# A change to a kernel

A Trainium2 kernel in Tile for eight cores. Each change is traced through the code before it is run; then its result is given, and at the end why.

## The inputs

From the reference program:

~~~python
D_MODEL = 1024
BATCH = 1
SEQ = 512
DEPTH = 1
HEAD_DIM = 64
A_HEADS = 8
A_KV = 2
A_GROUP = A_HEADS // A_KV
A_WINDOW = 128
B_HEADS = 8
B_KV = 2
B_GROUP = B_HEADS // B_KV
CMP_LEN = 32
CMP_STRIDE = 16
CMP_HIDDEN = 256
SLC_LEN = 64
SLC_TOPK = 16
B_WINDOW = 512
Q_BLOCK = 128
REL_BUCKETS = 32
REL_MAX_EXACT = 16
REL_MAX_DIST = 128
PEER_HEADS = 8
PEER_KEYS = 128
PEER_EXPERTS = PEER_KEYS * PEER_KEYS
PEER_QDIM = 256
PEER_HALF = PEER_QDIM // 2
PEER_TOPK = 16
PEER_CHUNK = 128
PLE_DIM = 256
EPS = 1e-6
A_QW = A_HEADS * HEAD_DIM
A_KVW = A_KV * HEAD_DIM
B_QW = B_HEADS * HEAD_DIM
B_KVW = B_KV * HEAD_DIM
IN_SPLIT_SIZES = (A_QW, A_KVW, A_KVW, B_QW, B_KVW, B_KVW, B_KVW, B_KVW, B_KVW, B_KVW, 3 * B_HEADS, 2 * D_MODEL)
IN_COLS = sum(IN_SPLIT_SIZES)
kernel_name = "hybrid_swa_nsa_peer_block"
_drawn_inputs = setup_float32
def setup_float32(seed: int = 0) -> dict:
    key = jax.random.key(0)
    ks = jax.random.split(key, 32)
    f32 = jnp.float32
    def nrm(k, shape, scale):
        return jax.random.normal(k, shape, f32) * scale
    L, D = DEPTH, D_MODEL
    return {
        'x': nrm(ks[0], (BATCH, SEQ, D), 1.0),
        'p': nrm(ks[1], (DEPTH, BATCH, SEQ, PLE_DIM), 1.0),
        'g_mix': 1.0 + nrm(ks[2], (L, D), 0.05),
        'w_in': nrm(ks[3], (L, D, IN_COLS), D ** -0.5),
        'a_sink': nrm(ks[4], (L, A_KV, A_GROUP), 0.5),
        'rel_bias': nrm(ks[5], (REL_BUCKETS, A_HEADS + B_HEADS), 0.5),
        'cmp_pos': nrm(ks[6], (L, CMP_LEN, HEAD_DIM), 0.1),
        'cmp_k_w1': nrm(ks[7], (L, CMP_LEN * HEAD_DIM, CMP_HIDDEN), (CMP_LEN * HEAD_DIM) ** -0.5),
        'cmp_k_w2': nrm(ks[8], (L, CMP_HIDDEN, HEAD_DIM), CMP_HIDDEN ** -0.5),
        'cmp_v_w1': nrm(ks[9], (L, CMP_LEN * HEAD_DIM, CMP_HIDDEN), (CMP_LEN * HEAD_DIM) ** -0.5),
        'cmp_v_w2': nrm(ks[10], (L, CMP_HIDDEN, HEAD_DIM), CMP_HIDDEN ** -0.5),
        'w_up_a': nrm(ks[11], (L, A_QW, D), A_QW ** -0.5),
        'w_up_b': nrm(ks[12], (L, B_QW, D), B_QW ** -0.5),
        'w_o': nrm(ks[13], (L, D, D), D ** -0.5),
        'g_ffn': 1.0 + nrm(ks[14], (L, D), 0.05),
        'peer_wq': nrm(ks[15], (L, D, PEER_HEADS * PEER_QDIM), D ** -0.5),
        'peer_k1': nrm(ks[16], (L, PEER_KEYS, PEER_HALF), PEER_HALF ** -0.5),
        'peer_k2': nrm(ks[17], (L, PEER_KEYS, PEER_HALF), PEER_HALF ** -0.5),
        'peer_u': nrm(ks[18], (L, PEER_EXPERTS, D), D ** -0.5),
        'peer_v': nrm(ks[19], (L, PEER_EXPERTS, D), 0.5),
        'g_ple': 1.0 + nrm(ks[20], (L, D), 0.05),
        'w_ple_gate': nrm(ks[21], (L, D, D), D ** -0.5),
        'w_ple': nrm(ks[22], (L, PLE_DIM, D), PLE_DIM ** -0.5),
        'g_final': 1.0 + nrm(ks[23], (D,), 0.05),
    }
def setup_float32(seed=0):
    import zlib
    import numpy as np
    out = dict(_drawn_inputs(seed))
    spreads = {}
    factors = {'a_sink': 6.374, 'g_ple': 6.548}
    for name, (base, spread) in spreads.items():
        noise = np.random.default_rng([zlib.crc32(name.encode()), seed]).standard_normal(out[name].shape)
        drawn = base * np.exp(spread * noise) if base else spread * noise
        out[name] = __import__('jax').numpy.asarray(drawn.astype(out[name].dtype))
    for name, factor in factors.items():
        out[name] = (out[name] * factor).astype(out[name].dtype)
    return out
def setup_inputs():
    return {k: jnp.asarray(v).astype(jnp.bfloat16) for k, v in setup_float32(0).items()}
~~~

## The kernel

This version passes the check below. Parts that the changes do not touch are left out, as marked.

~~~python
import numpy as np
import ml_dtypes
import concourse.bass as bass
import concourse.tile as tile
from concourse import mybir
from concourse.kernels.custom_comms.mesh import tile_mesh_einops_device
F32 = mybir.dt.float32
BF = mybir.dt.bfloat16
FH = mybir.dt.float16
I32 = mybir.dt.int32
ACT = mybir.ActivationFunctionType
ALU = mybir.AluOpType
AX = mybir.AxisListType
CORES = ("core_a", "core_b", "hbm")
GROUPS = [list(range(8))]
NEG = -1.0e30
EPS = 1e-6
BUCKET_START = [16, 19, 21, 24, 27, 31, 35, 40, 46, 52, 59, 67, 77, 87, 99, 113]
def input_shard_spec():
    return {
        "p": (None, None, CORES, None),
        "a_sink": (None, "core_a", ("core_b", "hbm")),
        "peer_u": (None, CORES, None),
        "peer_v": (None, CORES, None),
        "peer_wq": (None, None, CORES),
    }
def _bucket_of(d):
    if d < 16:
        return d
    return 15 + sum(1 for s in BUCKET_START if d >= s)
def _bias_select():
    sel = np.zeros((33, 2, 384), np.float32)
    for m in range(384):
        d = 255 - m
        if d >= 0:
            b = _bucket_of(d)
            sel[b, 0, m] = 1.0
            if d < 128:
                sel[b, 1, m] = 1.0
            else:
                sel[32, 1, m] = NEG
        else:
            sel[32, 0, m] = NEG
            sel[32, 1, m] = NEG
    return sel.astype(ml_dtypes.bfloat16)
def kernel(tc, ins, outs):
# ... lines 47 to 52 left out
    def kp(ap, p=128):
        return ap.rearrange("(c p) n -> p c n", p=p)
    E = mybir.EngineType
    SYNC = mybir.DependencyInfo(mybir.DependencyClass.Sync, mybir.DependencyReason.DATA)
# ... lines 57 to 62 left out
    ):
        def mm_tile(shape, name):
            return ps.tile(shape, F32, name=name, tag="mm", bufs=3)
        def tp_tile(shape, name, dt=BF):
            return ps.tile(shape, dt, name=name, tag="tp", bufs=3)
        def sm_tile(shape, name):
            return ps.tile(shape, F32, name=name, tag="sm", bufs=2)
        def after(ins, dep):
            tc.add_manual_dep(ins.ins, dep.ins.name, SYNC, reason="keep the DMA queue short")
        bulk = []
        def ld(out_, in_, gate=None, depth=None):
            ins = nc.sync.dma_start(out=out_, in_=in_)
            if depth is not None and len(bulk) >= depth:
                after(ins, bulk[-depth])
            if gate is not None:
                after(ins, gate)
            bulk.append(ins)
            return ins
        rel = con.tile([32, 16], BF, name="rel")
        sel_d = nc.inline_tensor(_bias_select(), name="bias_select")
        sel = con.tile([33, 2, 384], BF, name="sel", tag="c_g")
        grow = con.tile([32, 128], BF, name="grow")
        x_sb = big.tile([128, 4, 1024], BF, name="x_sb", tag="t8a")
        for n in range(4):
            ld(x_sb[:, n, :], x[n * 128:(n + 1) * 128, :])
            if n == 1:
                nc.sync.dma_start(out=grow[0:8, :], in_=ins["g_mix"][0].rearrange("(c p) -> c p", p=128))
        nc.sync.dma_start(out=rel[:], in_=ins["rel_bias"][:, :])
        nc.sync.dma_start(out=sel[:], in_=sel_d[:])
        wz = big.tile([128, 8, 920], BF, name="wz", tag="t16d")
        def wcol(dst, src, n):
            ld(wz[:, :, dst:dst + n], kp(w_in[:, bass.ds(src, n)]))
        wcol(0, pid * 64, 64)
        wcol(64, pid * 64 + 768, 64)
# ... lines 97 to 105 left out
        w1 = big.tile([128, 2, 16, 256], BF, name="w1", tag="t16a")
# ... lines 107 to 109 left out
        w2 = con.tile([128, 2, 2, 64], BF, name="w2")
# ... lines 111 to 113 left out
        uT = big.tile([128, 16, 8, 128], BF, name="uT")
        us = {}
        ub = big.tile([128, 8, 1024], BF, name="ub", tag="t16e")
        def load_u(e, gate=None):
            us[e] = ub[:, e - 8, :] if e >= 8 else wk.tile([128, 1024], BF, name=f"us{e}", tag="us", bufs=8)[:]
            ld(us[e], u_d[e * 128:(e + 1) * 128, :], depth=3, gate=gate)
        def tr_u(e, eng):
            ups = tp_tile([128, 8, 128], f"ups{e}")
            for c in range(8):
                nc.tensor.transpose(ups[:, c, :], us[e][:, c * 128:(c + 1) * 128], ident[:])
            if eng == "a":
                nc.scalar.copy(uT[:, e], ups[:])
            else:
                nc.vector.tensor_copy(uT[:, e], ups[:])
# ... lines 128 to 133 left out
        wup = big.tile([128, 8, 1024], BF, name="wup", tag="t16b")
# ... lines 135 to 137 left out
        wo = big.tile([128, 8, 1024], BF, name="wo", tag="t16c")
# ... lines 139 to 142 left out
        eps = con.tile([128, 1], F32, name="eps")
        nc.vector.memset(eps[:], EPS)
        junk = con.tile([128, 1], F32, name="junk")
        def preload(func):
            nc.scalar.activation(junk[:], eps[:], func)
        preload(ACT.Sqrt)
        ones = con.tile([128, 512], BF, name="ones")
        nc.vector.memset(ones[:], 1.0)
        def warm_up(n):
            wps = ps.tile([128, 512], F32, name="wps", tag="sm", bufs=2)
            for _ in range(n):
                nc.tensor.matmul(wps[:], lhsT=ones[:, 0:128], rhs=ones[:], start=True, stop=True)
        zl = con.tile([128, 128], BF, name="zl")
        nc.vector.memset(zl[:], 0.0)
        warm_up(9)
        ident = con.tile([128, 128], BF, name="ident")
        nc.vector.memset(ident[:], 1.0)
        nc.gpsimd.affine_select(out=ident[:], in_=ident[:], pattern=[[-1, 128]], compare_op=ALU.is_equal,
                                fill=0.0, base=0, channel_multiplier=1)
        cmask = con.tile([128, 4, 32], BF, name="cmask")
        nc.vector.memset(cmask[:], 0.0)
        nc.gpsimd.affine_select(out=cmask[:], in_=cmask[:], pattern=[[128, 4], [-16, 32]], compare_op=ALU.is_ge,
                                fill=NEG, base=-31, channel_multiplier=1)
        nc.gpsimd.memset(cmask[:, :, 31:32], -1.0e29)
        iota_i = con.tile([128, 128], I32, name="iota_i")
        nc.gpsimd.iota(iota_i[:], pattern=[[1, 128]], base=0, channel_multiplier=0)
        for j, nm in ((1, "g_ffn"), (2, "g_ple")):
            nc.gpsimd.dma_start(out=grow[8 * j:8 * j + 8, :], in_=ins[nm][0].rearrange("(c p) -> c p", p=128))
        nc.gpsimd.dma_start(out=grow[24:32, :], in_=ins["g_final"][:].rearrange("(c p) -> c p", p=128))
        idh = con.tile([128, 128], FH, name="idh")
        nc.vector.tensor_copy(idh[:], ident[:])
        idf = con.tile([128, 128], F32, name="idf")
        nc.vector.tensor_copy(idf[:], ident[:])
        id2 = con.tile([128, 64], FH, name="id2")
        nc.vector.tensor_add(id2[:], ident[:, 0:64], ident[:, 64:128])
        pos_sb = con.tile([32, 64], BF, name="pos_sb")
        nc.gpsimd.dma_start(out=pos_sb[:], in_=ins["cmp_pos"][0])
        sink1 = con.tile([128, 1], BF, name="sink1")
        nc.gpsimd.dma_start(out=sink1[:], in_=ins["a_sink"][0].to_broadcast((128, 1)))
        bA = con.tile([128, 257], BF, name="bA")
        bB = con.tile([128, 512], BF, name="bB")
        def bias_tiles():
            tabb = con.tile([33, 2, 128], BF, name="tabb")
            nc.vector.memset(tabb[32:33], 1.0)
            nc.scalar.copy(tabb[0:32, 0, :], rel[:, bass.ds(pid, 1)].to_broadcast((32, 128)))
            nc.scalar.copy(tabb[0:32, 1, :], rel[:, bass.ds(pid + 8, 1)].to_broadcast((32, 128)))
            for j in (1, 0):
                eps_ps = sm_tile([128, 384], f"eps_ps{j}")
                nc.tensor.matmul(eps_ps[:], lhsT=tabb[:, j, :], rhs=sel[:, 1 - j, :], start=True, stop=True)
                er = con.tile([128, 384], BF, name=f"erow{j}", tag=f"c_h{j}")
                nc.scalar.copy(er[:], eps_ps[:])
                scr = nc.dram_tensor(f"bias_scr{j}", [128, 384], BF, kind="Internal")
# ... lines 195 to 201 left out
        kk = con.tile([128, 2, 128], BF, name="kk")
        xo = con.tile([64, 1024], BF, name="xo", tag="c_d")
        p_sb = con.tile([64, 256], BF, name="p_sb")
        hT = big.tile([128, 8, 512], FH, name="hT", tag="t8b")
        ssq = con.tile([128, 4], F32, name="ssq")
        rstd = con.tile([128, 4], F32, name="rstd")
        xps = {}
        def x_evac(n):
            nc.vector.tensor_tensor(out=hT[:, :, n * 128:(n + 1) * 128], in0=xps[n][:],
                                    in1=gmix[:].unsqueeze(2).to_broadcast((128, 8, 128)), op=ALU.mult)
        for n in range(4):
            xsq = wk.tile([128, 1024], BF, name="xsq", tag="k2", bufs=4)
            nc.scalar.activation(xsq[:], x_sb[:, n, :], ACT.Square, accum_out=ssq[:, n:n + 1])
            nc.scalar.activation(rstd[:, n:n + 1], ssq[:, n:n + 1], ACT.Sqrt, bias=eps[:], scale=1.0 / 1024)
        def proj_into(pz, c0, m, t0, t1):
            for c in range(8):
                nc.tensor.matmul(pz[:, t0:t1], lhsT=wz[:, c, c0:c0 + m], rhs=hT[:, c, t0:t1], start=(c == 0), stop=(c == 7))
# ... lines 219 to 222 left out
        gmix = con.tile([128, 8], F32, name="gmix")
        for n in range(4):
            nc.vector.reciprocal(rstd[:, n:n + 1], rstd[:, n:n + 1])
            xn = wk.tile([128, 1024], FH, name="xn", tag="k2", bufs=4)
# ... lines 227 to 246 left out
        def proj(c0, m, halves=1):
            pz = mm_tile([m, 512], f"pz{c0}")
            proj_into(pz, c0, m, 0, 512)
            return pz
        qT = con.tile([128, 512], FH, name="qT", tag="c_a")
        kT = con.tile([128, 512], FH, name="kT", tag="c_e")
        kwT = con.tile([128, 512], FH, name="kwT", tag="c_f")
        vcT = con.tile([64, 512], FH, name="vcT")
        cin = con.tile([128, 2, 16, 31], FH, name="cin", tag="c_b")
        vnat = con.tile([128, 4, 192], FH, name="vnat", tag="c_i")
        eg = con.tile([128, 4, 3], F32, name="eg")
        osn = con.tile([128, 8, 64], FH, name="osn")
        PTc = con.tile([31, 4, 128], FH, name="PTc")
        vc = con.tile([31, 64], FH, name="vc")
        kcT = con.tile([128, 31], FH, name="kcT")
        mx = con.tile([128, 4, 3], F32, name="mx")
        den = con.tile([128, 4, 3], F32, name="den")
        def geo(i):
            nk = (i + 1) * 128
            k0 = max(i - 1, 0) * 128
            return nk, k0, nk - k0
        PP = big.tile([128, 8064], FH, name="PP", tag="t16f")
# ... lines 269 to 277 left out
        def fill_cmp(j, src):
            for l2 in range(2):
                v = src.rearrange("d (b l2) -> d b l2", l2=2)[:, :, l2]
                for lh in range(2):
                    vv = v[:, lh * 8:lh * 8 + 31 * 8].rearrange("d (b l) -> d l b", l=8)
                    nc.gpsimd.tensor_tensor(
                        out=cin[l2 * 64:(l2 + 1) * 64, j, lh * 8:(lh + 1) * 8, :], in0=vv,
                        in1=posT[:, lh * 8:(lh + 1) * 8, l2:l2 + 1].to_broadcast((64, 8, 31)), op=ALU.add)
        def score(i, b):
            nk, k0, na = geo(i)
            qs = slice(i * 128, (i + 1) * 128)
            P = Pt[i]
            o, w, bias, q_, k_, kn = (
                (0, nk, bB[:, 512 - nk:512], qT[64:128, qs], kT[64:128, 0:nk], nk),
                (nk, nk, bB[:, 512 - nk:512], qT[64:128, qs], kwT[64:128, 0:nk], nk),
                (2 * nk, na + 1, bA[:, 256 - na:257], qT[0:64, qs], kT[0:64, k0:nk], na),
            )[b]
            s_ = tp_tile([128, w], f"s{i}_{b}", F32) if b == 2 else mm_tile([128, w], f"s{i}_{b}")
            nc.tensor.matmul(s_[:], lhsT=ident[:], rhs=bias, start=True, stop=False, skip_group_check=True)
            nc.tensor.matmul(s_[:, 0:kn], lhsT=q_, rhs=k_, start=False, stop=True, skip_group_check=True)
            nc.vector.tensor_reduce(mx[:, i, b:b + 1], s_[:], axis=AX.X, op=ALU.max, negate=True)
            nc.scalar.activation(P[:, o:o + w], s_[:], ACT.Exp, bias=mx[:, i, b:b + 1], accum_out=den[:, i, b:b + 1])
        def scale_p(i):
            nk, k0, na = geo(i)
            P = Pt[i]
            nc.vector.tensor_mul(den[:, i, 0:2], den[:, i, 0:2], eg[:, i, 1:3])
            nc.vector.reciprocal(den[:, i], den[:, i])
            for b, o, w in ((0, 0, nk), (1, nk, nk), (2, 2 * nk, na)):
                nc.vector.tensor_scalar_mul(P[:, o:o + w], P[:, o:o + w], den[:, i, b:b + 1])
        def trans(i):
            nk, k0, na = geo(i)
            nb = (2 * nk + na) // 128
            P, PT = Pt[i], PTt[i]
            for b0 in range(0, nb, 8):
                n_ = min(8, nb - b0)
                pt = tp_tile([128, n_, 128], f"pt{i}_{b0}", FH)
                for b in range(n_):
                    nc.tensor.transpose(pt[:, b, :], P[:, (b0 + b) * 128:(b0 + b + 1) * 128], idh[:])
                h_ = max(n_ // 2, 1)
                nc.vector.tensor_copy(PT[:, b0:b0 + h_, :], pt[:, 0:h_, :])
                if n_ > h_:
                    nc.scalar.copy(PT[:, b0 + h_:b0 + n_, :], pt[:, h_:n_, :])
        def pv_(i):
            nk, k0, na = geo(i)
            PT, n = PTt[i], i + 1
            def acc(rows, lhsT, rhs):
                nc.tensor.matmul(ops[rows, i, :], lhsT=lhsT, rhs=rhs, start=False, stop=False, skip_group_check=True)
            for kb in range(na // 128):
                acc(slice(0, 64), vnat[:, k0 // 128 + kb, 0:64], PT[:, 2 * n + kb, :])
            for kb in range(n):
                acc(slice(64, 128), vnat[:, kb, 64:128], PT[:, kb, :])
                acc(slice(64, 128), vnat[:, kb, 128:192], PT[:, n + kb, :])
        proj_into(pk_, 128, 128, 0, 256)
        proj_into(pq_, 0, 128, 256, 512)
        proj_into(pk_, 128, 128, 256, 512)
        nc.scalar.mul(qT[:], pq_[:], 0.125)
        nc.scalar.copy(kT[:], pk_[:])
        posps = tp_tile([64, 32], "posps")
        nc.tensor.transpose(posps[:], pos_sb[:], ident[0:32, 0:32])
        posT = con.tile([64, 16, 2], F32, name="posT")
        nc.vector.tensor_copy(posT[:], posps[:].rearrange("p (a b) -> p a b", b=2))
# ... lines 339 to 353 left out
        def values(n):
            pv = sm_tile([128, 192], f"pv{n}")
            for c in range(8):
                nc.tensor.matmul(pv[:], lhsT=hT[:, c, n * 128:(n + 1) * 128], rhs=wz[:, c, 448:640],
                                 start=(c == 0), stop=(c == 7))
            nc.scalar.copy(vnat[:, n, :], pv[:])
        mgs = con.tile([128, 8, 2, 64], FH, name="mgs", tag="c_c")
        def merge_gate(j):
            pm = proj(664 + 128 * j, 128)
            em = wk.tile([128, 512], FH, name="em", tag="k2", bufs=4)
            nc.scalar.activation(em[:], pm[:], ACT.Tanh, scale=0.5)
            nc.vector.tensor_scalar(mgs[:, :, j, :], em[:].rearrange("p (s t) -> p s t", s=8), 0.5, 0.5, op0=ALU.mult, op1=ALU.add)
# ... lines 366 to 380 left out
        hv = con.tile([128, 4, 31], F32, name="hv")
        nc.vector.tensor_copy(hv[:], hps[:].rearrange("p a b c -> p (a b) c")[:, :, 0:31])
        h2_ = con.tile([128, 4, 31], F32, name="h2_")
# ... lines 384 to 388 left out
        hid = con.tile([128, 4, 31], FH, name="hid")
# ... lines 390 to 398 left out
        nc.scalar.mul(kcT[64:128, :], kvc[64:128, 0, 0:31], 0.5)
        nc.scalar.mul(vc[:], kvc[0:31, 1, :], 0.5)
        score(1, 2)
        score(1, 1)
        values(2)
        sc_ = sm_tile([128, 4, 32], "sc_")
        nc.tensor.matmul(sc_[:], lhsT=ident[:], rhs=cmask[:], start=True, stop=False, skip_group_check=True)
        for i in range(4):
            nc.tensor.matmul(sc_[:, i, 0:31], lhsT=qT[64:128, i * 128:(i + 1) * 128], rhs=kcT[64:128, :], start=False,
                             stop=(i == 3), skip_group_check=True)
        mxc = con.tile([128, 4], F32, name="mxc")
        dnc = con.tile([128, 4], F32, name="dnc")
        pcf = con.tile([128, 4, 32], F32, name="pcf")
        pch = con.tile([128, 4, 32], FH, name="pch")
        nc.vector.tensor_reduce(mxc[:], sc_[:], axis=AX.X, op=ALU.max)
        nc.vector.tensor_tensor(out=pcf[:], in0=sc_[:], in1=mxc[:].unsqueeze(2).to_broadcast((128, 4, 32)), op=ALU.subtract)
        nc.scalar.activation(pcf[:], pcf[:], ACT.Exp)
        trans(2)
        score(0, 0)
        score(0, 2)
        score(0, 1)
        scale_p(1)
        values(3)
        nc.vector.tensor_reduce(dnc[:], pcf[:], axis=AX.X, op=ALU.add)
        nc.vector.tensor_mul(dnc[:], dnc[:], eg[:, :, 0])
        nc.vector.reciprocal(dnc[:], dnc[:])
        nc.vector.tensor_tensor(out=pch[:], in0=pcf[:], in1=dnc[:].unsqueeze(2).to_broadcast((128, 4, 32)), op=ALU.mult)
        scale_p(0)
        trans(1)
        pct = tp_tile([31, 4, 128], "pct", FH)
        for i in range(4):
            nc.tensor.transpose(pct[:, i, :], pch[:, i, 0:31], idh[:])
        nc.vector.tensor_copy(PTc[:], pct[:])
        trans(0)
        ops = sm_tile([128, 4, 128], "ops")
        ops_f = ops[:].rearrange("p i t -> p (i t)")
        nc.tensor.matmul(ops_f, lhsT=zl[:], rhs=ones[:], start=True, stop=False, skip_group_check=True)
        nc.tensor.matmul(ops_f[64:128], lhsT=vc[:], rhs=PTc[:].rearrange("p i t -> p (i t)"), start=False, stop=False, skip_group_check=True)
        for i in (3, 2, 1, 0):
            pv_(i)
        nc.vector.tensor_copy(osn[:, 0:4], ops[:, 0:2].rearrange("p i (s t) -> p (i s) t", s=2))
        nc.scalar.copy(osn[:, 4:8], ops[:, 2:4].rearrange("p i (s t) -> p (i s) t", s=2))
        orc = con.tile([128, 8, 64], FH, name="orc")
        tile_mesh_einops_device(tc, orc[:], osn[:], rearrange="R P S F -> S P R F", replica_groups=GROUPS)
        merge_gate(1)
        tr_u(0, "a")
        mgr = con.tile([128, 8, 2, 64], FH, name="mgr")
        f3 = "p s a t -> p s (a t)"
        tile_mesh_einops_device(tc, mgr[:].rearrange(f3), mgs[:].rearrange(f3), rearrange="R P S F -> S P R F",
                                replica_groups=GROUPS, stream="m")
        preload(ACT.Sqrt)
        gps3 = tp_tile([128, 32], "gps3")
        nc.tensor.transpose(gps3[:], grow[:], ident[0:32, 0:32])
        gT = con.tile([128, 32], F32, name="gT")
        nc.vector.tensor_copy(gT[:], gps3[:])
        gffn, gple, gfin = (gT[:, 8 * j:8 * j + 8] for j in (1, 2, 3))
        kkps = tp_tile([128, 2, 128], "kkps")
        for j in range(2):
            nc.tensor.transpose(kkps[:, j, :], kk[:, j, :], ident[:])
        kkT = con.tile([128, 2, 128], BF, name="kkT")
        nc.vector.tensor_copy(kkT[:], kkps[:])
        pps = tp_tile([128, 2, 64], "pps")
        for j in range(2):
            nc.tensor.transpose(pps[:, j, :], p_sb[:, j * 128:(j + 1) * 128], ident[0:64, 0:64])
        pT = con.tile([128, 2, 64], BF, name="pT")
        nc.vector.tensor_copy(pT[:], pps[:])
        tr_u(1, "v")
        x2p = mm_tile([128, 8, 64], "x2p")
        nc.tensor.matmul(x2p[:].rearrange("p c t -> p (c t)"), lhsT=zl[:], rhs=ones[:], start=True, stop=False, skip_group_check=True)
        for c in range(8):
            nc.tensor.matmul(x2p[:, c, :], lhsT=xo[:, c * 128:(c + 1) * 128], rhs=ident[0:64, 0:64], start=False, stop=False,
                             skip_group_check=True)
        mix = con.tile([128, 8, 64], FH, name="mix")
        for h in range(2):
# ... lines 473 to 483 left out
            mixa = wk.tile([128, 4, 64], F32, name="mixa", tag="k2", bufs=4)
            mixb = wk.tile([128, 4, 64], F32, name="mixb", tag="k2", bufs=4)
            nc.vector.tensor_mul(mixa[:], ya[:], mgr[:, cs, 0, :])
            nc.vector.tensor_mul(mixb[:], yb[:], mgr[:, cs, 1, :])
            nc.vector.tensor_add(mix[:, cs, :], mixa[:], mixb[:])
        wq = big.tile([128, 8, 256], BF, name="wq", tag="t16f")
        for c in range(2):
            ld(wq[:, 4 * c:4 * c + 4], kp(ins["peer_wq"][0][c * 512:(c + 1) * 512]), depth=3)
        for ks in (range(4), range(4, 8)):
            for c in range(8):
                for k in ks:
                    nc.tensor.matmul(x2p[:, c, :], lhsT=wo[:, k, c * 128:(c + 1) * 128], rhs=mix[:, k, :],
                                     start=False, stop=(k == 7), skip_group_check=True)
        def b3(ap2):
            return ap2.unsqueeze(1).to_broadcast((128, 8, 64))
        def gb(g, n=8):
            return g.unsqueeze(2).to_broadcast((128, n, 64))
        x2T = con.tile([128, 8, 64], F32, name="x2T")
        h2T = con.tile([128, 8, 64], FH, name="h2T")
        sq = wk.tile([128, 8, 64], BF, name="sq", tag="k2", bufs=4)
        xg = wk.tile([128, 8, 64], F32, name="xg", tag="k2", bufs=4)
        for cs in (slice(0, 4), slice(4, 8)):
            nc.scalar.activation(sq[:, cs], x2p[:, cs], ACT.Square)
            nc.vector.tensor_tensor(out=xg[:, cs], in0=x2p[:, cs], in1=gb(gffn[:, cs], 4), op=ALU.mult)
        tr_u(2, "a")
        st = sm_tile([128, 64], "st_ffn")
        for c in range(8):
            nc.tensor.matmul(st[:], lhsT=ones[:, 0:128], rhs=sq[:, c, :], start=(c == 0), stop=(c == 7))
        rs = wk.tile([128, 64], F32, name="rs")
        nc.scalar.activation(rs[:], st[:], ACT.Sqrt, bias=eps[:], scale=1.0 / 1024)
        nc.vector.reciprocal(rs[:], rs[:])
        h2_i = nc.vector.tensor_tensor(out=h2T[:], in0=xg[:], in1=b3(rs[:]), op=ALU.mult)
        for e in range(12, 16):
            load_u(e, gate=h2_i)
        nc.scalar.copy(x2T[:], x2p[:])
        preload(ACT.Gelu_apprx_tanh)
        hall = big.tile([128, 8, 8, 64], FH, name="hall", tag="t8a")
        tile_mesh_einops_device(tc, hall[:].rearrange("p r c t -> p r (c t)"), h2T[:].rearrange("p c t -> p (c t)"),
                                repeat="R P F -> S P R F", replica_groups=GROUPS)
        for e in range(3, 12):
            tr_u(e, "va"[e % 2])
        pq = con.tile([128, 2, 8, 64], FH, name="pq", tag="c_a")
        V = con.tile([128, 2, 4, 16], F32, name="V")
        for f in range(2):
# ... lines 528 to 530 left out
            qs = con.tile([128, 8, 64], FH, name=f"qs{f}", tag=("c_e", "c_f")[f])
            nc.vector.tensor_copy(qs[:], qp[:])
            tile_mesh_einops_device(tc, pq[:, f], qs[:], rearrange="R P S F -> S P R F", replica_groups=GROUPS, stream=f"q{f}")
        def route(f):
            sps = tp_tile([128, 4, 128], f"rs{f}", F32)
            for g4 in range(4):
                nc.tensor.matmul(sps[:, g4, :], lhsT=pq[:, f, 2 * g4:2 * g4 + 2, :].rearrange("p a t -> p (a t)"),
                                 rhs=kkT[:, f, :], start=True, stop=True)
            sp = wk.tile([128, 4, 128], F32, name=f"sp{f}", tag="k2", bufs=4)
            nc.vector.scalar_tensor_tensor(out=sp[:].bitcast(I32), in0=sps[:].bitcast(I32), scalar=-128,
                                           in1=iota_i[:].unsqueeze(1).to_broadcast((128, 4, 128)),
                                           op0=ALU.bitwise_and, op1=ALU.bitwise_or)
            sp2 = wk.tile([128, 4, 128], F32, name=f"sp2{f}", tag="k2", bufs=4)
# ... lines 544 to 550 left out
        iota_r = big.tile([128, 128, 16], FH, name="iota_r", tag="t8b")
        nc.gpsimd.tensor_copy(iota_r[:], iota_i[:].unsqueeze(2).to_broadcast((128, 128, 16)))
        act = big.tile([128, 16, 512], FH, name="act", tag="t16e")
        def act_e(e):
            ap_ = mm_tile([128, 8, 64], f"ap{e}")
            for c in range(8):
                a0 = nc.tensor.matmul(ap_[:], lhsT=uT[:, e, c, :], rhs=hall[:, :, c, :], start=(c == 0), stop=(c == 7))
            nc.scalar.activation(act[:, e, :], ap_[:].rearrange("p r t -> p (r t)"), ACT.Gelu_apprx_tanh)
            return a0
# ... lines 560 to 563 left out
        v_h = [big.tile([128, 8, 1024], BF, name=f"v{j}", tag=t) for j, t in ((0, "t16a"), (1, "t16c"))]
# ... lines 565 to 571 left out
        Ix = con.tile([128, 2, 4, 16], I32, name="Ix")
        nc.vector.tensor_scalar(Ix[:, 0], V[:, 0].bitcast(I32), 127, 7, op0=ALU.bitwise_and, op1=ALU.logical_shift_left)
        nc.vector.tensor_scalar(Ix[:, 1], V[:, 1].bitcast(I32), 127, None, op0=ALU.bitwise_and)
        cand = con.tile([128, 4, 54], F32, name="cand", tag="c_g")
        pay = con.tile([128, 4, 54], I32, name="pay", tag="c_h0")
# ... lines 577 to 586 left out
        SC = con.tile([128, 4, 16], F32, name="SC")
        SP = con.tile([128, 4, 16], F32, name="SP")
        def top16(dst, src, nm):
            c2 = wk.tile([128, 4, 54], F32, name=f"c2{nm}", tag="c2", bufs=1)
            for g4 in range(4):
                nc.vector.max(out=dst[:, g4, 0:8], in_=src[:, g4, :])
            for g4 in range(4):
                nc.vector.match_replace(out=c2[:, g4, :], in_to_replace=dst[:, g4, 0:8], in_values=src[:, g4, :], imm_value=-3.0e38)
            for g4 in range(4):
                nc.vector.max(out=dst[:, g4, 8:16], in_=c2[:, g4, :])
# ... lines 597 to 599 left out
        gd = con.tile([128, 4, 16], F32, name="gd")
        nc.vector.tensor_tensor(out=gd[:], in0=SC[:], in1=SC[:, :, 0:1].to_broadcast((128, 4, 16)), op=ALU.subtract)
        ge = con.tile([128, 4, 16], F32, name="ge")
# ... lines 603 to 610 left out
        i1i = con.tile([128, 4, 16], I32, name="i1i")
        i2i = con.tile([128, 4, 16], I32, name="i2i")
        nc.vector.tensor_scalar(i2i[:], SPi, 127, None, op0=ALU.bitwise_and)
        nc.vector.tensor_scalar(i1i[:], SPi, 0x3F80, 7, op0=ALU.bitwise_and, op1=ALU.logical_shift_right)
        gs = con.tile([128, 4], F32, name="gs")
        nc.vector.tensor_reduce(gs[:], ge[:], axis=AX.X, op=ALU.add)
        nc.vector.reciprocal(gs[:], gs[:])
        Xm = con.tile([128, 3, 2, 64], FH, name="Xm", tag="c_h1")
        nc.gpsimd.memset(Xm[:], 0.0)
        for hp in range(2):
# ... lines 621 to 623 left out
            nc.vector.tensor_copy(v4(1), i2i[pr])
            nc.vector.tensor_tensor(out=v4(2), in0=ge[pr], in1=gs[pr].unsqueeze(2).to_broadcast((64, 4, 16)), op=ALU.mult)
        tps = sm_tile([128, 3, 64], "tps")
        for q in range(3):
            nc.tensor.matmul(tps[:, q, :], lhsT=Xm[:, q].rearrange("p a b -> p (a b)"), rhs=id2[:], start=True, stop=True)
        T3 = con.tile([128, 3, 64], FH, name="T3", tag="c_i")
        nc.vector.tensor_copy(T3[:], tps[:])
        ohm = big.tile([128, 2, 2, 128, 16], FH, name="ohm", tag="t16d")
        Gs = big.tile([128, 4, 8, 16, 16], FH, name="Gs", tag="t16b")
        Gr = big.tile([128, 4, 8, 16, 16], FH, name="Gr", tag="t16f")
        f4 = "p s i t -> p s (i t)"
        def w_mult(e, q0, q1):
            a4 = act[:, e, :].rearrange("p (r q t) -> p r q t", r=8, q=4)[:, :, q0:q1, :]
            nc.vector.tensor_mul(a4, a4, Gr[:, q0:q1, :, e, :].rearrange("p q r t -> p r q t"))
        act_e(7)
        es = iter(range(8, 16))
        for q in range(4):
            oh = ohm[:, q % 2]
            tb = lambda k: T3[:, k, 16 * q:16 * q + 16].unsqueeze(1).to_broadcast((128, 128, 16))
            nc.vector.tensor_tensor(out=oh[:, 0], in0=iota_r[:], in1=tb(0), op=ALU.is_equal)
            nc.vector.tensor_tensor(out=oh[:, 0], in0=oh[:, 0], in1=tb(2), op=ALU.mult)
            nc.vector.tensor_tensor(out=oh[:, 1], in0=iota_r[:], in1=tb(1), op=ALU.is_equal)
            if q == 3:
                for e in range(14):
                    w_mult(e, 0, 2)
            for t4 in range(4):
                gp = sm_tile([128, 4, 128], f"gp{q}_{t4}")
                for tt in range(4):
                    t = t4 * 4 + tt
                    nc.tensor.matmul(gp[:, tt, :], lhsT=oh[:, 1, :, t], rhs=oh[:, 0, :, t], start=True, stop=True)
                g_out = Gs[:, q, :, :, t4 * 4:t4 * 4 + 4].rearrange("p s i t -> p (s i) t")
                if q == 3 and t4 % 2:
                    nc.vector.tensor_copy(g_out, gp[:].rearrange("p t i -> p i t"))
                else:
                    nc.scalar.copy(g_out, gp[:].rearrange("p t i -> p i t"))
                if t4 == 1:
                    act_e(next(es))
            tile_mesh_einops_device(tc, Gr[:, q].rearrange(f4), Gs[:, q].rearrange(f4), rearrange="R P S F -> S P R F", replica_groups=GROUPS)
            act_e(next(es))
        wple = big.tile([128, 2, 1024], BF, name="wple", tag="t8b")
        ld(wple[:], kp(ins["w_ple"][0]), depth=2)
        wg = big.tile([128, 8, 1024], BF, name="wg", tag="t16d")
        for e in (14, 15):
# ... lines 667 to 669 left out
        x3T = con.tile([128, 8, 64], F32, name="x3T", tag="c_b")
        g3 = con.tile([128, 8, 64], BF, name="g3", tag="c_e")
        sq3 = con.tile([128, 8, 64], BF, name="sq3", tag="c_f")
        snd_a = big.tile([128, 4096], FH, name="snd_a", tag="t16b")
        rcv_a = big.tile([128, 4096], FH, name="rcv_a", tag="t8a")
        snd_t, rcv_t, snds = [], [], {}
        for h, dcs in enumerate(((0, 1), (2, 3), (4, 5), (6,), (7,))):
            sl = slice(dcs[0] * 512, (dcs[-1] + 1) * 512)
            snd_t.append(snd_a[:, sl].rearrange("p (s d t) -> p s d t", s=8, t=64))
            rcv_t.append(rcv_a[:, sl].rearrange("p (r d t) -> p r d t", r=8, t=64))
            for d, dc in enumerate(dcs):
                snds[dc] = snd_t[h][:, :, d, :]
        sgp = tp_tile([128, 8, 64], "sgp", F32)
        st3 = tp_tile([128, 64], "st3", F32)
        zero = con.tile([128, 512], BF, name="zero", tag="c_a")
# ... lines 685 to 687 left out
        PIECES = ((0, 1), (2, 3), (4, 5), (6,), (7,))
        ops_ = {}
        def out_mm(dc, q0, q1):
            if dc not in ops_:
                ops_[dc] = mm_tile([128, 512], f"op{dc}")
            o4 = ops_[dc][:].rearrange("p (s q t) -> p s q t", s=8, q=4)[:, :, q0:q1, :]
            for e in range(16):
                a4 = act[:, e, :].rearrange("p (r q t) -> p r q t", r=8, q=4)[:, :, q0:q1, :]
                o0 = nc.tensor.matmul(o4, lhsT=v_h[e // 8][:, e % 8, dc * 128:(dc + 1) * 128], rhs=a4, start=(e == 0), stop=(e == 15))
            return o0
        def out_dc(dc, q0=0):
            o0 = out_mm(dc, q0, 4)
            op_ = ops_[dc]
            last_o.append(o0)
            o3 = op_[:].rearrange("p (s t) -> p s t", s=8)
            if dc % 2 == 0 or dc == 7:
                nc.vector.tensor_copy(snds[dc], o3)
            else:
                nc.scalar.copy(snds[dc], o3)
        def send(h):
            tile_mesh_einops_device(tc, rcv_t[h].rearrange("p r d t -> p r (d t)"), snd_t[h].rearrange("p s d t -> p s (d t)"),
                                    rearrange="R P S F -> S P R F", replica_groups=GROUPS)
        def sum_piece(h):
            n = len(PIECES[h])
            ks = slice(PIECES[h][0], PIECES[h][0] + n)
            sp_ = sm_tile([128, n, 64], f"xs{h}")
            for r in range(8):
                nc.tensor.matmul(sp_[:], lhsT=idh[:], rhs=rcv_t[h][:, r], start=(r == 0), stop=(r == 7))
            nc.vector.tensor_add(x3T[:, ks, :], sp_[:], x2T[:, ks, :])
            nc.scalar.activation(sq3[:, ks, :], x3T[:, ks, :], ACT.Square)
            nc.vector.tensor_tensor(out=g3[:, ks, :], in0=x3T[:, ks, :], in1=gb(gple[:, ks], n), op=ALU.mult)
        def gate_piece(h):
            for k in PIECES[h]:
                for c in range(8):
                    nc.tensor.matmul(sgp[:, c, :], lhsT=wg[:, k, c * 128:(c + 1) * 128], rhs=g3[:, k, :],
                                     start=False, stop=(k == 7), skip_group_check=True)
            for k in PIECES[h]:
                nc.tensor.matmul(st3[:], lhsT=ones[:, 0:128], rhs=sq3[:, k, :], start=(k == 0), stop=(k == 7), skip_group_check=True)
        out_mm(0, 0, 2)
        out_mm(1, 0, 2)
        out_dc(0, 2)
        for c in range(8):
            ld(wg[:, c:c + 1], kp(ins["w_ple_gate"][0][c * 128:(c + 1) * 128]), depth=2, gate=last_o[0])
        pwp = sm_tile([128, 8, 64], "pwp")
        for c in range(8):
            for k in range(2):
                nc.tensor.matmul(pwp[:, c, :], lhsT=wple[:, k, c * 128:(c + 1) * 128], rhs=pT[:, k, :], start=(k == 0), stop=(k == 1))
        pwT = con.tile([128, 8, 64], F32, name="pwT", tag="c_c")
        nc.scalar.mul(pwT[:], pwp[:], 0.5)
        preload(ACT.Sqrt)
        out_dc(1, 2)
        send(0)
# ... lines 740 to 753 left out
        send(4)
        gate_piece(2)
        sum_piece(3)
        gate_piece(3)
        sum_piece(4)
        gate_piece(4)
        rs3 = wk.tile([128, 64], F32, name="rs3", tag="rs")
        nc.scalar.activation(rs3[:], st3[:], ACT.Sqrt, bias=eps[:], scale=1.0 / 1024)
        preload(ACT.Tanh)
        nc.vector.reciprocal(rs3[:], rs3[:])
        x4T = wk.tile([128, 8, 64], F32, name="x4T", tag="k2", bufs=4)
        sg = wk.tile([128, 8, 64], F32, name="sg", tag="k2", bufs=4)
        sq4 = wk.tile([128, 8, 64], BF, name="sq4", tag="k2", bufs=4)
        yT = wk.tile([128, 8, 64], BF, name="yT", tag="k2", bufs=4)
        st4 = sm_tile([64, 1], "st4")
        hs = (slice(0, 4), slice(4, 8))
        for c in hs:
            nc.vector.tensor_tensor(out=sg[:, c], in0=sgp[:, c], in1=rs3[:].unsqueeze(1).to_broadcast((128, 4, 64)), op=ALU.mult)
            nc.scalar.activation(sg[:, c], sg[:, c], ACT.Tanh, scale=0.5)
        for c in hs:
            nc.vector.scalar_tensor_tensor(out=sg[:, c], in0=sg[:, c], scalar=1.0, in1=pwT[:, c], op0=ALU.add, op1=ALU.mult)
            nc.vector.tensor_add(x4T[:, c], sg[:, c], x3T[:, c])
            nc.scalar.activation(sq4[:, c], x4T[:, c], ACT.Square)
            nc.vector.tensor_tensor(out=yT[:, c], in0=x4T[:, c], in1=gb(gfin[:, c], 4), op=ALU.mult)
        preload(ACT.Sqrt)
        yps = [ps.tile([64, 4, 128], BF, name=f"yps{h}", tag="mm", bufs=3) for h in range(2)]
        for h in range(2):
            for c in range(4):
                nc.tensor.transpose(yps[h][:, c, :], yT[:, 4 * h + c, :], ident[:])
        for c in range(8):
            nc.tensor.matmul(st4[:], lhsT=sq4[:, c, :], rhs=ones[:, 0:1], start=(c == 0), stop=(c == 7))
        rs4 = wk.tile([64, 1], F32, name="rs4")
        nc.scalar.activation(rs4[:], st4[:], ACT.Sqrt, bias=eps[0:64], scale=1.0 / 1024)
        nc.vector.reciprocal(rs4[:], rs4[:])
        yo = con.tile([64, 1024], BF, name="yo", tag="c_d")
        yall = big.tile([64, 2, 8, 512], BF, name="yall", tag="t16b")
        for h in range(2):
            yh = yo[:, h * 512:(h + 1) * 512]
            if h == 0:
                nc.vector.tensor_scalar_mul(yh, yps[h][:].rearrange("p c d -> p (c d)"), rs4[:])
            else:
                nc.scalar.mul(yh, yps[h][:].rearrange("p c d -> p (c d)"), rs4[:])
            tile_mesh_einops_device(tc, yall[:, h], yh, repeat="R P F -> S P R F", replica_groups=GROUPS, stream=f"y{h}")
            nc.sync.dma_start(out=out[0].rearrange("(r t) d -> t r d", r=8)[:, :, h * 512:(h + 1) * 512], in_=yall[:, h])
~~~

## The check

Each version is built for the chip and then run in the instruction-level simulator with its race detector on. The run must end, and the outputs must be finite and agree with the reference within bounds. A version can fail by a data race, a semaphore race, a deadlock, NaN or inf, wrong values, a read of memory that it has not written, or a refusal by the build. The simulator fills memory that was never written with NaN and refuses most reads of bytes that still belong to an earlier tile. Tile gives a tile its slot at its first write; tiles of one tag take their slots in the order in which the code first writes them, while other ready work may be reordered; a deadlock over slots is found when the kernel is built.

## Change 1, to the kernel above

~~~diff
--- before.py
+++ after.py
@@ -81,7 +81,7 @@
         rel = con.tile([32, 16], BF, name="rel")
         sel_d = nc.inline_tensor(_bias_select(), name="bias_select")
         sel = con.tile([33, 2, 384], BF, name="sel", tag="c_g")
-        grow = con.tile([32, 128], BF, name="grow")
+        grow = con.tile([24, 128], BF, name="grow")
         x_sb = big.tile([128, 4, 1024], BF, name="x_sb", tag="t8a")
         for n in range(4):
             ld(x_sb[:, n, :], x[n * 128:(n + 1) * 128, :])
@@ -168,7 +168,6 @@
         nc.gpsimd.iota(iota_i[:], pattern=[[1, 128]], base=0, channel_multiplier=0)
         for j, nm in ((1, "g_ffn"), (2, "g_ple")):
             nc.gpsimd.dma_start(out=grow[8 * j:8 * j + 8, :], in_=ins[nm][0].rearrange("(c p) -> c p", p=128))
-        nc.gpsimd.dma_start(out=grow[24:32, :], in_=ins["g_final"][:].rearrange("(c p) -> c p", p=128))
         idh = con.tile([128, 128], FH, name="idh")
         nc.vector.tensor_copy(idh[:], ident[:])
         idf = con.tile([128, 128], F32, name="idf")
@@ -313,10 +312,10 @@
                 pt = tp_tile([128, n_, 128], f"pt{i}_{b0}", FH)
                 for b in range(n_):
                     nc.tensor.transpose(pt[:, b, :], P[:, (b0 + b) * 128:(b0 + b + 1) * 128], idh[:])
-                h_ = max(n_ // 2, 1)
-                nc.vector.tensor_copy(PT[:, b0:b0 + h_, :], pt[:, 0:h_, :])
-                if n_ > h_:
-                    nc.scalar.copy(PT[:, b0 + h_:b0 + n_, :], pt[:, h_:n_, :])
+                if n_ == 8:
+                    nc.scalar.copy(PT[:, b0:b0 + n_, :], pt[:])
+                else:
+                    nc.vector.tensor_copy(PT[:, b0:b0 + n_, :], pt[:])
         def pv_(i):
             nk, k0, na = geo(i)
             PT, n = PTt[i], i + 1
@@ -414,6 +413,9 @@
         nc.vector.tensor_tensor(out=pcf[:], in0=sc_[:], in1=mxc[:].unsqueeze(2).to_broadcast((128, 4, 32)), op=ALU.subtract)
         nc.scalar.activation(pcf[:], pcf[:], ACT.Exp)
         trans(2)
+        ops = sm_tile([128, 4, 128], "ops")
+        ops_f = ops[:].rearrange("p i t -> p (i t)")
+        nc.tensor.matmul(ops_f, lhsT=zl[:], rhs=ones[:], start=True, stop=False, skip_group_check=True)
         score(0, 0)
         score(0, 2)
         score(0, 1)
@@ -424,20 +426,18 @@
         nc.vector.reciprocal(dnc[:], dnc[:])
         nc.vector.tensor_tensor(out=pch[:], in0=pcf[:], in1=dnc[:].unsqueeze(2).to_broadcast((128, 4, 32)), op=ALU.mult)
         scale_p(0)
+        pv_(3)
         trans(1)
+        pv_(2)
         pct = tp_tile([31, 4, 128], "pct", FH)
         for i in range(4):
             nc.tensor.transpose(pct[:, i, :], pch[:, i, 0:31], idh[:])
         nc.vector.tensor_copy(PTc[:], pct[:])
         trans(0)
-        ops = sm_tile([128, 4, 128], "ops")
-        ops_f = ops[:].rearrange("p i t -> p (i t)")
-        nc.tensor.matmul(ops_f, lhsT=zl[:], rhs=ones[:], start=True, stop=False, skip_group_check=True)
         nc.tensor.matmul(ops_f[64:128], lhsT=vc[:], rhs=PTc[:].rearrange("p i t -> p (i t)"), start=False, stop=False, skip_group_check=True)
-        for i in (3, 2, 1, 0):
-            pv_(i)
-        nc.vector.tensor_copy(osn[:, 0:4], ops[:, 0:2].rearrange("p i (s t) -> p (i s) t", s=2))
-        nc.scalar.copy(osn[:, 4:8], ops[:, 2:4].rearrange("p i (s t) -> p (i s) t", s=2))
+        pv_(1)
+        pv_(0)
+        nc.vector.tensor_copy(osn[:], ops[:].rearrange("p i (s t) -> p (i s) t", s=2))
         orc = con.tile([128, 8, 64], FH, name="orc")
         tile_mesh_einops_device(tc, orc[:], osn[:], rearrange="R P S F -> S P R F", replica_groups=GROUPS)
         merge_gate(1)
@@ -447,11 +447,11 @@
         tile_mesh_einops_device(tc, mgr[:].rearrange(f3), mgs[:].rearrange(f3), rearrange="R P S F -> S P R F",
                                 replica_groups=GROUPS, stream="m")
         preload(ACT.Sqrt)
-        gps3 = tp_tile([128, 32], "gps3")
-        nc.tensor.transpose(gps3[:], grow[:], ident[0:32, 0:32])
-        gT = con.tile([128, 32], F32, name="gT")
+        gps3 = tp_tile([128, 24], "gps3")
+        nc.tensor.transpose(gps3[:], grow[:], ident[0:24, 0:24])
+        gT = con.tile([128, 24], F32, name="gT")
         nc.vector.tensor_copy(gT[:], gps3[:])
-        gffn, gple, gfin = (gT[:, 8 * j:8 * j + 8] for j in (1, 2, 3))
+        gffn, gple = (gT[:, 8 * j:8 * j + 8] for j in (1, 2))
         kkps = tp_tile([128, 2, 128], "kkps")
         for j in range(2):
             nc.tensor.transpose(kkps[:, j, :], kk[:, j, :], ident[:])
@@ -502,10 +502,8 @@
         h2T = con.tile([128, 8, 64], FH, name="h2T")
         sq = wk.tile([128, 8, 64], BF, name="sq", tag="k2", bufs=4)
         xg = wk.tile([128, 8, 64], F32, name="xg", tag="k2", bufs=4)
-        for cs in (slice(0, 4), slice(4, 8)):
-            nc.scalar.activation(sq[:, cs], x2p[:, cs], ACT.Square)
-            nc.vector.tensor_tensor(out=xg[:, cs], in0=x2p[:, cs], in1=gb(gffn[:, cs], 4), op=ALU.mult)
-        tr_u(2, "a")
+        nc.scalar.activation(sq[:], x2p[:], ACT.Square)
+        nc.vector.tensor_tensor(out=xg[:], in0=x2p[:], in1=gb(gffn), op=ALU.mult)
         st = sm_tile([128, 64], "st_ffn")
         for c in range(8):
             nc.tensor.matmul(st[:], lhsT=ones[:, 0:128], rhs=sq[:, c, :], start=(c == 0), stop=(c == 7))
@@ -520,7 +518,7 @@
         hall = big.tile([128, 8, 8, 64], FH, name="hall", tag="t8a")
         tile_mesh_einops_device(tc, hall[:].rearrange("p r c t -> p r (c t)"), h2T[:].rearrange("p c t -> p (c t)"),
                                 repeat="R P F -> S P R F", replica_groups=GROUPS)
-        for e in range(3, 12):
+        for e in range(2, 12):
             tr_u(e, "va"[e % 2])
         pq = con.tile([128, 2, 8, 64], FH, name="pq", tag="c_a")
         V = con.tile([128, 2, 4, 16], F32, name="V")
@@ -636,7 +634,8 @@
             a4 = act[:, e, :].rearrange("p (r q t) -> p r q t", r=8, q=4)[:, :, q0:q1, :]
             nc.vector.tensor_mul(a4, a4, Gr[:, q0:q1, :, e, :].rearrange("p q r t -> p r q t"))
         act_e(7)
-        es = iter(range(8, 16))
+        act_e(8)
+        es = iter(range(9, 16))
         for q in range(4):
             oh = ohm[:, q % 2]
             tb = lambda k: T3[:, k, 16 * q:16 * q + 16].unsqueeze(1).to_broadcast((128, 128, 16))
@@ -652,14 +651,14 @@
                     t = t4 * 4 + tt
                     nc.tensor.matmul(gp[:, tt, :], lhsT=oh[:, 1, :, t], rhs=oh[:, 0, :, t], start=True, stop=True)
                 g_out = Gs[:, q, :, :, t4 * 4:t4 * 4 + 4].rearrange("p s i t -> p (s i) t")
-                if q == 3 and t4 % 2:
-                    nc.vector.tensor_copy(g_out, gp[:].rearrange("p t i -> p i t"))
-                else:
-                    nc.scalar.copy(g_out, gp[:].rearrange("p t i -> p i t"))
+                nc.scalar.copy(g_out, gp[:].rearrange("p t i -> p i t"))
                 if t4 == 1:
                     act_e(next(es))
             tile_mesh_einops_device(tc, Gr[:, q].rearrange(f4), Gs[:, q].rearrange(f4), rearrange="R P S F -> S P R F", replica_groups=GROUPS)
-            act_e(next(es))
+            if q < 3:
+                act_e(next(es))
+        gfr = wk.tile([64, 1024], BF, name="gfr", tag="us", bufs=8)
+        ld(gfr[:], ins["g_final"][:].unsqueeze(0).to_broadcast((64, 1024)), depth=2)
         wple = big.tile([128, 2, 1024], BF, name="wple", tag="t8b")
         ld(wple[:], kp(ins["w_ple"][0]), depth=2)
         wg = big.tile([128, 8, 1024], BF, name="wg", tag="t16d")
@@ -710,9 +709,13 @@
         def sum_piece(h):
             n = len(PIECES[h])
             ks = slice(PIECES[h][0], PIECES[h][0] + n)
-            sp_ = sm_tile([128, n, 64], f"xs{h}")
-            for r in range(8):
-                nc.tensor.matmul(sp_[:], lhsT=idh[:], rhs=rcv_t[h][:, r], start=(r == 0), stop=(r == 7))
+            if h < 3:
+                sp_ = wk.tile([128, n, 64], F32, name=f"xs{h}", tag="k2", bufs=4)
+                nc.vector.tensor_reduce(sp_[:], rcv_t[h].rearrange("p r d t -> p d t r"), axis=AX.X, op=ALU.add)
+            else:
+                sp_ = sm_tile([128, n, 64], f"xs{h}")
+                for r in range(8):
+                    nc.tensor.matmul(sp_[:], lhsT=idh[:], rhs=rcv_t[h][:, r], start=(r == 0), stop=(r == 7))
             nc.vector.tensor_add(x3T[:, ks, :], sp_[:], x2T[:, ks, :])
             nc.scalar.activation(sq3[:, ks, :], x3T[:, ks, :], ACT.Square)
             nc.vector.tensor_tensor(out=g3[:, ks, :], in0=x3T[:, ks, :], in1=gb(gple[:, ks], n), op=ALU.mult)
@@ -728,12 +731,6 @@
         out_dc(0, 2)
         for c in range(8):
             ld(wg[:, c:c + 1], kp(ins["w_ple_gate"][0][c * 128:(c + 1) * 128]), depth=2, gate=last_o[0])
-        pwp = sm_tile([128, 8, 64], "pwp")
-        for c in range(8):
-            for k in range(2):
-                nc.tensor.matmul(pwp[:, c, :], lhsT=wple[:, k, c * 128:(c + 1) * 128], rhs=pT[:, k, :], start=(k == 0), stop=(k == 1))
-        pwT = con.tile([128, 8, 64], F32, name="pwT", tag="c_c")
-        nc.scalar.mul(pwT[:], pwp[:], 0.5)
         preload(ACT.Sqrt)
         out_dc(1, 2)
         send(0)
@@ -754,6 +751,12 @@
         send(4)
         gate_piece(2)
         sum_piece(3)
+        pwp = sm_tile([128, 8, 64], "pwp")
+        for c in range(8):
+            for k in range(2):
+                nc.tensor.matmul(pwp[:, c, :], lhsT=wple[:, k, c * 128:(c + 1) * 128], rhs=pT[:, k, :], start=(k == 0), stop=(k == 1))
+        pwT = con.tile([128, 8, 64], F32, name="pwT", tag="c_c")
+        nc.scalar.mul(pwT[:], pwp[:], 0.5)
         gate_piece(3)
         sum_piece(4)
         gate_piece(4)
@@ -761,27 +764,28 @@
         nc.scalar.activation(rs3[:], st3[:], ACT.Sqrt, bias=eps[:], scale=1.0 / 1024)
         preload(ACT.Tanh)
         nc.vector.reciprocal(rs3[:], rs3[:])
-        x4T = wk.tile([128, 8, 64], F32, name="x4T", tag="k2", bufs=4)
+        x4T = wk.tile([128, 8, 64], BF, name="x4T", tag="k2", bufs=4)
         sg = wk.tile([128, 8, 64], F32, name="sg", tag="k2", bufs=4)
         sq4 = wk.tile([128, 8, 64], BF, name="sq4", tag="k2", bufs=4)
-        yT = wk.tile([128, 8, 64], BF, name="yT", tag="k2", bufs=4)
         st4 = sm_tile([64, 1], "st4")
+        warm_up(6)
         hs = (slice(0, 4), slice(4, 8))
         for c in hs:
             nc.vector.tensor_tensor(out=sg[:, c], in0=sgp[:, c], in1=rs3[:].unsqueeze(1).to_broadcast((128, 4, 64)), op=ALU.mult)
             nc.scalar.activation(sg[:, c], sg[:, c], ACT.Tanh, scale=0.5)
+        preload(ACT.Sqrt)
         for c in hs:
             nc.vector.scalar_tensor_tensor(out=sg[:, c], in0=sg[:, c], scalar=1.0, in1=pwT[:, c], op0=ALU.add, op1=ALU.mult)
+        for c in hs:
             nc.vector.tensor_add(x4T[:, c], sg[:, c], x3T[:, c])
             nc.scalar.activation(sq4[:, c], x4T[:, c], ACT.Square)
-            nc.vector.tensor_tensor(out=yT[:, c], in0=x4T[:, c], in1=gb(gfin[:, c], 4), op=ALU.mult)
-        preload(ACT.Sqrt)
         yps = [ps.tile([64, 4, 128], BF, name=f"yps{h}", tag="mm", bufs=3) for h in range(2)]
-        for h in range(2):
-            for c in range(4):
-                nc.tensor.transpose(yps[h][:, c, :], yT[:, 4 * h + c, :], ident[:])
+        for c in range(4):
+            nc.tensor.transpose(yps[0][:, c, :], x4T[:, c, :], ident[:])
         for c in range(8):
             nc.tensor.matmul(st4[:], lhsT=sq4[:, c, :], rhs=ones[:, 0:1], start=(c == 0), stop=(c == 7))
+        for c in range(4):
+            nc.tensor.transpose(yps[1][:, c, :], x4T[:, 4 + c, :], ident[:])
         rs4 = wk.tile([64, 1], F32, name="rs4")
         nc.scalar.activation(rs4[:], st4[:], ACT.Sqrt, bias=eps[0:64], scale=1.0 / 1024)
         nc.vector.reciprocal(rs4[:], rs4[:])
@@ -789,9 +793,7 @@
         yall = big.tile([64, 2, 8, 512], BF, name="yall", tag="t16b")
         for h in range(2):
             yh = yo[:, h * 512:(h + 1) * 512]
-            if h == 0:
-                nc.vector.tensor_scalar_mul(yh, yps[h][:].rearrange("p c d -> p (c d)"), rs4[:])
-            else:
-                nc.scalar.mul(yh, yps[h][:].rearrange("p c d -> p (c d)"), rs4[:])
+            nc.vector.scalar_tensor_tensor(out=yh, in0=yps[h][:].rearrange("p c d -> p (c d)"), scalar=rs4[:],
+                                           in1=gfr[:, h * 512:(h + 1) * 512], op0=ALU.mult, op1=ALU.mult)
             tile_mesh_einops_device(tc, yall[:, h], yh, repeat="R P F -> S P R F", replica_groups=GROUPS, stream=f"y{h}")
             nc.sync.dma_start(out=out[0].rearrange("(r t) d -> t r d", r=8)[:, :, h * 512:(h + 1) * 512], in_=yall[:, h])
~~~

### Trace

1. The hunks, in order.
- `grow` shrinks from 32 to 24 rows.
- The gpsimd load of `g_final` into rows 24:32 goes.
- `trans` evacuates each `pt` by one engine, ScalarE for 8 blocks and VectorE otherwise.
- `ops` (tag `sm`, 2 slots) and its zeroing matmul move to after `trans(2)`. `pv_(3)` and `pv_(2)` move earlier, and `osn` gets one copy.
- `gps3` and `gT` take 24 columns, and `gfin` goes.
- `sq` and `xg` are made in one piece; `tr_u(2)` moves into the loop `range(2, 12)`.
- `act_e(8)` moves ahead of the q loop, and `es` starts at 9.
- All `g_out` copies are on ScalarE.
- `gfr` (tag `us`) is new, loaded by DMA.
- `sum_piece(0..2)` reduce on VectorE into a `k2` tile.
- `pwp` and `pwT` move after `sum_piece(3)`.
- The tail has `x4T` in BF, no `yT`, a `warm_up(6)`, `preload(ACT.Sqrt)` earlier and transposes of `x4T`. Both `yh` come from `scalar_tensor_tensor` with `gfr`.

2. `grow`: are all 24 rows written before `transpose(gps3[:], grow[:], ident[0:24, 0:24])`? Rows 0:8 come from `g_mix` on sync; j = 1 and 2 write 8:16 and 16:24. The output is [128, 24] in BF, as the input is, and the identity is 24 by 24. `gffn` is gT 8:16 and `gple` is 16:24. The only printed reader of `gfin` was the removed `yT` line. How `gmix` is filled stands in lines left out; every printed reader fits 24 rows.

3. `trans`: block counts are (2nk + na)/128. For i=3: 1280/128 = 10, pieces of 8 and 2. For i=2: 1024/128 = 8. For i=1: 6. For i=0: 3. Either branch writes `PT[:, b0:b0 + n_, :]` from the whole `pt`, so every block that the old two copies wrote is still written. `pt` at 8 blocks is 8·128·2 = 2048 bytes, one bank, and fp16 PSUM is only read by these engines.

4. `ops` in the `sm` rotation: can it starve with 2 slots? First writes run pv2, `sc_`, `ops`, then pv3. `ops` takes pv2's slot once `nc.scalar.copy(vnat[:, n, :], pv[:])` has read it. pv3 takes `sc_`'s slot, whose last reader is the subtract into `pcf`, coded before `ops`. No further `sm` tile is first written before the `osn` copy. The waits point only at earlier work, so no cycle forms.

5. Accumulation in `ops`: the zeroing matmul writes 128 partitions by 512 fp32, the whole bank, with `start=True`. Every later write has `start=False`. The Trainium skill's PSUM page states that a first_mm matmul clears bits over its own bank and written quadrants; the transposes and scores now interleaved target other live tiles, hence other banks. The bits of `ops` stay set, and addition is free in order. So pv_(3) and pv_(2) ahead of the `vc` matmul give the same sums.

6. Are the operands of the moved `pv_` calls ready? pv_(3) reads `vnat[:, 0..3]`; `values(3)` stands before it in the new text. It reads PTt[3], blocks 0..9; the call `trans(3)` is in lines left out, and the printed text has trans(2), trans(1), trans(0) with the old order 3 first. pv_(2) reads 8 blocks from `trans(2)`, printed earlier. pv_(1) follows trans(1), and pv_(0) follows trans(0). The `PTt` layout is not printed; reading earlier than before cannot meet a later overwrite of the same buffer.

7. `osn`: source steps are i·128 + s·64, which merge to one 8-step of 64, so [128, 8, 64] matches the destination. VectorE reads PSUM and writes fp16 in SBUF, which is legal.

8. `sq` and `xg`: `gb(gffn)` uses n = 8, giving (128, 8, 64), equal to `x2p`. Moving `tr_u(2)` leaves each e below 12 transposed once: 0 and 1 printed, 2..11 in the loop. Its evacuation is "va"[0], VectorE. All of `uT[:, 2]` is written before `act_e(2)`, which needs `hall` and comes later.

9. `es`: `iter(range(9, 16))` has 7 items. q=0 takes 9 and 10, q=1 takes 11 and 12, q=2 takes 13 and 14, and q=3 takes 15 at t4 == 1 and none at the end. That is 7 calls, so no StopIteration. At q == 3 the `w_mult` loop needs e 0..13; by then 0..14 are written. `act_e(15)` runs before the multiplies for 14 and 15 after the loop. `act_e(8)` before the loop needs `uT[:, 8]`, made in the range loop.

10. `gfr`: the slot. `us` has 8 buffers, and `load_u` uses the tag only for e < 8, so at most 8 tiles. `gfr` is the ninth and waits on the transposes of an early one, long since issued. It holds 1024·2 = 2048 bytes per partition, equal to a `us` tile, so no space grows. The source [1, 1024] repeated 64 times is a broadcast read. The DMA page of the Trainium skill allows a source to repeat. Both sides are BF, so no cast arises on the sync queue. Depth 2 ties it to an earlier entry of `bulk`, never a later one.

11. `sum_piece` for h < 3: `rcv_t[h]` is (p, r=8, d=2, t=64); the view "p d t r" puts r innermost, axis X, so the output is [128, 2, 64] in F32. No low-precision output arises. Summation covers the same eight r as the removed matmuls. The tile is 512 bytes in `k2`. Each xs is freed by the `tensor_add`, and no other printed `k2` tile is live there, so four slots suffice.

12. `sm` at the tail: is `st4` a problem, named before `warm_up(6)` but written after it? First writes are xs3, pwp, xs4, wps, st4. pwp is read by `nc.scalar.mul(pwT[:], pwp[:], 0.5)`, and xs4 by its add. wps takes pwp's slot; st4 takes xs4's slot. wps has no reader and frees after its matmuls. PE waits only for evacuations already coded. `pwT` is written before its use in the tail, and `wple` stays in `t8b` with no printed successor.

13. The tail: `sg` is first written before `x4T`, with at most three `k2` tiles live, so declaration order does no harm. `x4T` is BF, `ident` is BF and `yps` is BF, a legal transpose. `yps[0]`, st4 and `yps[1]` lie in three tiles and three banks, so the start of st4 does not disturb either. st4 sums `sq4` over all eight c, both halves being written by then.

14. `scalar_tensor_tensor`: in0 is PSUM [64, 512], in1 is SBUF [64, 512], and the scalar is [64, 1] F32. VectorE permits one PSUM tensor input; all start at partition 0. Column c·128 + d of half h is feature h·512 + c·128 + d, which matches `gfr[:, h * 512:(h + 1) * 512]`. The result is x4·rs4·g, once each. `g_final` is applied after the transpose instead of before, so only one BF rounding moves. `rs4` comes from the BF-rounded `x4T`, about 0.4 per cent per element at most and averaged over 1024 squares.

15. The tables: `preload(ACT.Sqrt)` follows both Tanh calls, and only Square stands between it and the Sqrt on st4. ScalarE's queue is FIFO in the Trainium skill, and loads are placed before activations that need them anyway.

16. Weighing: no step ends in a fault. The riskiest new access is the early `ops` holding one of two `sm` slots across `values(3)` and the reordered `pv_` calls. It is closed by the subtract into `pcf`, which frees `sc_`'s slot for pv3, and by the lone `start=True` on that bank. What remains open is unprinted: the `PTt` layout and the `gmix` lines. The forecast is a pass.

Verdict before the run: it passes the check (chance of passing: 86 in 100).

### Result

The version passed the check.

## Why change 1 passed

A near version read memory that it had not written, or went out of bounds:

~~~text
concourse.bass_interp.WorkerFailure: Worker process crashed during simulation: 1 (exit code 1), 2 (exit code 1), 3 (exit code 1), 4 (exit code 1), 5 (exit code 1), 6 (exit code 1), 7 (exit code 1), 8 (exit code 1)
Worker 1 raised RuntimeError: Attempt to read data for sbuf tensor vnat_370 (id: 62) accessed memory that's uninitialized
(The other workers' errors are in this exception's `raised`, and on stderr.)
~~~

From that version to this one:

~~~diff
--- before.py
+++ after.py
@@ -417,5 +417,4 @@
         ops_f = ops[:].rearrange("p i t -> p (i t)")
         nc.tensor.matmul(ops_f, lhsT=zl[:], rhs=ones[:], start=True, stop=False, skip_group_check=True)
-        pv_(3)
         score(0, 0)
         score(0, 2)
@@ -428,4 +427,5 @@
         nc.vector.tensor_tensor(out=pch[:], in0=pcf[:], in1=dnc[:].unsqueeze(2).to_broadcast((128, 4, 32)), op=ALU.mult)
         scale_p(0)
+        pv_(3)
         trans(1)
         pv_(2)
~~~

The easiest place to break was the early start of the `ops` accumulation. `pv_(3)` takes `n = 4` and `k0 = 256`. Its first loop reads `vnat[:, 2, 0:64]` and `vnat[:, 3, 0:64]`, and its second reads `vnat[:, kb, 64:128]` and `vnat[:, kb, 128:192]` for kb 0 to 3. Block 3 is written only by `values(3)`, through `nc.scalar.copy(vnat[:, n, :], pv[:])`.

In the passing text `values(3)` comes before `scale_p(0)`, and `pv_(3)` comes after it. The read therefore follows the write in program order and gets a dependency on it. The near version called `pv_(3)` right after the zeroing matmul, ahead of `score(0, 0)` and so ahead of `values(3)`. No earlier writer of block 3 existed, so nothing could hold the matmul back until that copy. The message names `vnat_370` as uninitialised memory, which fits; it does not name the block, so block 3 is the likely one, the only one whose writer came later.

The deciding rule comes from the code and the check: a read that precedes its only writer in the text has no write to wait for, and the simulator refuses unwritten memory. `pv_(2)` reads only blocks 0 to 2, written by `values(2)` and earlier calls, of which those for 0 and 1 are not printed.

On a chip. No chip run of this version is shown, and a pass in the simulator leaves that open.

The trace in hindsight. The forecast was right. Step 6 decided it: "`values(3)` stands before it in the new text" is exactly what the near version lacked. Recounted: the block counts 10, 8, 6 and 3, the seven items of `es`, and the `sm` order xs3, pwp, xs4, wps, st4 all agree with the code. Step 16 named the `sm` slots as the riskiest access, while the order of `values(3)` and `pv_(3)` was the nearer danger; step 6 had already closed it. Step 6 rested on left-out lines for `trans(3)` and the layout of `PTt`, step 2 for `gmix`, and step 9 for `act_e` of the first experts. The passing run settles those doubts for the simulator.

To carry over. When an accumulation is started earlier to overlap other work, list the highest block index that each moved reader touches, and check that the call which writes that block stands before it in the text.
